# A change to a kernel

A Trainium2 kernel in Tile. Each change is traced through the code before it is run; then its result is given, and at the end why.

## The inputs

From the reference program:

~~~python
D_MODEL = 1024
BATCH = 1
SEQ = 512
DEPTH = 1
CTX_LEN = 256
GRID_W = 64
EPS = 1e-6
N_MOD = 9
D_FF = 2816
M_HEADS = 4
M_HD = 128
M_W = M_HEADS * M_HD
CONV_W = 3
CHUNK = 128
POOL_WINDOWS = (2, 4, 8, 16)
POOL_GROUPS = len(POOL_WINDOWS)
POOL_W = 512
POOL_GW = POOL_W // POOL_GROUPS
MIX_W = M_W + POOL_W
M_COLS = 3 * M_W + 4 * M_HEADS
IN_COLS = M_COLS + POOL_W
kernel_name = 'hybrid_mlstm_pool_macaron_dit'
_drawn_inputs = setup_inputs
def setup_inputs(seed: int = 0) -> dict:
    key = jax.random.key(seed)
    ks = jax.random.split(key, 24)
    nrm = lambda k, shape, s: jax.random.normal(k, shape, jnp.float32) * s
    f_base = jnp.linspace(3.0, 6.0, M_HEADS, dtype=jnp.float32)
    return {
        'x': nrm(ks[0], (BATCH, SEQ, D_MODEL), 1.0),
        'c': nrm(ks[1], (BATCH, D_MODEL), 1.0),
        'ctx': nrm(ks[2], (BATCH, CTX_LEN, D_MODEL), 1.0),
        'c_ctx': nrm(ks[3], (D_MODEL,), 1.0),
        'w_mod': nrm(ks[4], (DEPTH, D_MODEL, N_MOD * D_MODEL), D_MODEL ** -0.5),
        'b_mod': nrm(ks[5], (DEPTH, N_MOD * D_MODEL), 0.02),
        'norm_pre': 1.0 + nrm(ks[6], (DEPTH, 3, D_MODEL), 0.05),
        'norm_post': 1.0 + nrm(ks[7], (DEPTH, 3, D_MODEL), 0.05),
        'ffn_w_in': nrm(ks[8], (DEPTH, 2, D_MODEL, 2 * D_FF), D_MODEL ** -0.5),
        'ffn_w_out': nrm(ks[9], (DEPTH, 2, D_FF, D_MODEL), D_FF ** -0.5),
        'w_in': nrm(ks[10], (DEPTH, D_MODEL, IN_COLS), D_MODEL ** -0.5),
        'w_out': nrm(ks[11], (DEPTH, MIX_W, D_MODEL), MIX_W ** -0.5),
        'conv_w': nrm(ks[12], (DEPTH, CONV_W, M_W), CONV_W ** -0.5),
        'conv_b': nrm(ks[13], (DEPTH, M_W), 0.02),
        'w_q': nrm(ks[14], (DEPTH, M_HEADS, M_HD, M_HD), M_HD ** -0.5),
        'w_k': nrm(ks[15], (DEPTH, M_HEADS, M_HD, M_HD), M_HD ** -0.5),
        'i_bias': nrm(ks[16], (DEPTH, 2, M_HEADS), 0.1),
        'f_bias': f_base + nrm(ks[17], (DEPTH, 2, M_HEADS), 0.1),
        'head_norm': 1.0 + nrm(ks[18], (DEPTH, M_W), 0.05),
        'pool_w': nrm(ks[19], (DEPTH, POOL_GROUPS, POOL_GW, POOL_GW), POOL_GW ** -0.5),
        'pool_scale': 1.0 + nrm(ks[20], (DEPTH, POOL_W), 0.1),
    }
def setup_inputs(seed=0):
    import zlib
    import numpy as np
    out = dict(_drawn_inputs(seed))
    spreads = {}
    factors = {'conv_b': 4.894, 'i_bias': 8.0, 'head_norm': 4.97}
    for name, (base, spread) in spreads.items():
        noise = np.random.default_rng([zlib.crc32(name.encode()), seed]).standard_normal(out[name].shape)
        drawn = base * np.exp(spread * noise) if base else spread * noise
        out[name] = __import__('jax').numpy.asarray(drawn.astype(out[name].dtype))
    for name, factor in factors.items():
        out[name] = (out[name] * factor).astype(out[name].dtype)
    return out
~~~

## The kernel

This version passes the check below. Parts that the changes do not touch are left out, as marked.

~~~python
from contextlib import ExitStack
import concourse.bass as bass
import concourse.tile as tile
from concourse import mybir
from concourse._compat import with_exitstack
from concourse.masks import make_identity
F32 = mybir.dt.float32
F32R = mybir.dt.float32r
BF16 = mybir.dt.bfloat16
AF = mybir.ActivationFunctionType
ALU = mybir.AluOpType
PSUM = bass.MemoryType.PSUM
DRAM = bass.MemoryType.DRAM
P = 128
D = 1024
KD = D // P
DFF = 2816
NF = DFF // P
NCTX = 256
NLAT = 512
NT = NCTX + NLAT
NTT = NT // P
NH = 4
M_W = 512
GCOL = 3 * M_W
PCOL = GCOL + 16
EPS = 1e-6
# ... lines 28 to 33 stand in the diff
               pool_scale, pool_inv, out, dbg=None):
    nc = tc.nc
    V, S, G, T = nc.vector, nc.scalar, nc.gpsimd, nc.tensor
    load = nc.sync.dma_start
    dbg = dbg or {}
    const = ctx.enter_context(tc.tile_pool(name="const", bufs=1))
    ypool = ctx.enter_context(tc.tile_pool(name="ypool", bufs=1))
    wpool = ctx.enter_context(tc.tile_pool(name="wpool", bufs=8))
    rpool = ctx.enter_context(tc.tile_pool(name="rpool", bufs=4))
    spool = ctx.enter_context(tc.tile_pool(name="spool", bufs=8))
    dpool = ctx.enter_context(tc.tile_pool(name="dpool", bufs=1, space=DRAM))
    ps_a = ctx.enter_context(tc.tile_pool(name="ps_a", bufs=4, space=PSUM))
    ps_z = ctx.enter_context(tc.tile_pool(name="ps_z", bufs=2, space=PSUM))
    ps_t = ctx.enter_context(tc.tile_pool(name="ps_t", bufs=2, space=PSUM))
    def pa():
        return ps_a.tile([P, 512], F32, tag="a", name="pa")
    def pz():
        return ps_z.tile([P, 512], F32, tag="z", name="pz")
    def pt():
        return ps_t.tile([P, 512], F32, tag="t", name="pt")
    def raw():
        return rpool.tile([P, D], F32, tag="raw", name="raw")
    def small(n=8):
        return spool.tile([P, 8], F32, tag="sm", name="sm")[:, 0:n]
    def sub_to(eng, out_ap, a, b):
        eng.tensor_tensor(out=out_ap, in0=a, in1=b, op=ALU.subtract)
    def split_w(src, pool=wpool, tag="win", lo_eng=V):
        hi = pool.tile([P, D], F32R, tag=tag, name=tag + "h")
        lo = pool.tile([P, D], F32R, tag=tag, name=tag + "l")
        S.copy(hi, src)
        sub_to(lo_eng, lo, src, hi.bitcast(F32))
        return hi, lo
    def mm3(out_ap, wh, wl, xh, xl, first, last):
        T.matmul(out_ap, lhsT=wh, rhs=xh, start=first, stop=False)
        T.matmul(out_ap, lhsT=wl, rhs=xh, start=False, stop=False)
        T.matmul(out_ap, lhsT=wh, rhs=xl, start=False, stop=last)
# ... lines 70 to 73 left out
    def kc(t, n=P):
        return t.rearrange("p (k c) -> p k c", c=n)
    ident = const.tile([P, P], F32, name="ident")
    make_identity(nc, ident)
    ones_r = const.tile([P, P], F32R, name="ones_r")
    ones = const.tile([P, P], F32, name="ones")
# ... lines 80 to 95 left out
    T.transpose(out=ppc[:, 0:64], in_=prow, identity=ident[0:64, 0:64])
    pcol = const.tile([P, 64], F32, name="pcol")
    V.tensor_copy(pcol, ppc[:, 0:64])
    sc = const.tile([P, 16], F32, name="sc")
    S.activation(out=sc, in_=pcol[:, 0:16], func=AF.Silu)
# ... lines 101 to 104 left out
    def power(ms, n):
        r = small(n)
        G.tensor_tensor(out=r, in0=ms, in1=mhalf[:, 0:n], op=ALU.pow)
        return r
    def square_to(ssq, src, junk):
        S.activation(out=junk, in_=src, func=AF.Square, scale=D ** -0.5, accum_out=ssq)
    def rstd1(src, junk):
        ms = small(1)
        square_to(ms, src, junk)
        m2 = small(1)
        G.tensor_scalar(out=m2, in0=ms, scalar1=EPS, scalar2=None, op0=ALU.add)
        return power(m2, 1)
    def rstd2(halves):
        m2 = small(1)
        G.tensor_scalar(out=m2, in0=halves[:, 0:1], scalar1=halves[:, 1:2], scalar2=EPS, op0=ALU.add, op1=ALU.add)
        return power(m2, 1)
    yh = ypool.tile([P, KD, NT], F32R, name="yh")
    yl = ypool.tile([P, KD, NT], F32R, name="yl")
# ... lines 123 to 129 stand in the diff
                cs = slice(h * 512, (h + 1) * 512)
                V.scalar_tensor_tensor(out=z[:, cs], in0=z[:, cs], scalar=r, in1=gc[:, cs], op0=ALU.mult, op1=ALU.mult)
                V.tensor_add(z[:, cs], z[:, cs], xr[:, cs])
                load(store[:, cs], z[:, cs])
            return
        V.scalar_tensor_tensor(out=z, in0=z, scalar=r, in1=gc, op0=ALU.mult, op1=ALU.mult)
        V.tensor_add(z, z, xr)
        if store is not None:
            load(store, z)
        r2 = rstd1(z, junk)
# ... lines 140 to 157 stand in the diff
        load(tl, rows[key].broadcast_to([P, D]))
        return tl
    def columns(name, keys):
        n = len(keys)
        crow = spool.tile([32, P], F32, tag="crow", name="crow", bufs=1)
        for i, key in enumerate(keys):
            load(crow[8 * i:8 * i + 8, :], rows[key].rearrange("o (k p) -> (o k) p", p=P))
        p = pt()
        T.transpose(out=p[:, 0:8 * n], in_=crow[0:8 * n, :], identity=ident[0:8 * n, 0:8 * n])
# ... lines 167 to 169 left out
    class Ffn:
        def __init__(self, wi, wo_ap, tiles, c_lo, c_hi, pool, done, filler, junk):
            self.wi, self.wo_ap, self.tiles, self.c_lo, self.pool = wi, wo_ap, tiles, c_lo, pool
            self.done, self.filler, self.junk = done, filler, junk
            self.ncol = c_hi - c_lo
            self.g, self.w = {}, {}
# ... lines 176 to 193 left out
        def block(self, f, c0, n):
            qs = (pa(), pa())
            for i in range(2):
                wh, wl = self.w[f][i]
# ... lines 198 to 206 left out
        def out_g(self, fs, first, last):
            ws = []
# ... lines 209 to 213 left out
            for i, t in enumerate(self.tiles):
                halves = small(2)
                for h in range(2):
                    q = pz()
                    cols = slice(h * 512, (h + 1) * 512)
                    for j, f in enumerate(fs):
                        gh, gl = self.g[f]
                        wh, wl = ws[j]
# ... lines 222 to 231 left out
        def run(self, blocks_of, started=()):
            groups = [list(range(2 * i, min(NF, 2 * i + 2))) for i in range((NF + 1) // 2)]
            for i, gr in enumerate(groups):
# ... lines 235 to 237 left out
                if i == 0:
                    self.z = self.pool.tile([P, len(self.tiles), D], F32, tag="z", name="z", bufs=1)
                else:
                    self.out_g(groups[i - 1], i == 1, False)
            self.out_g(groups[-1], False, True)
    with ExitStack() as sx:
        pool = sx.enter_context(tc.tile_pool(name="ffn1", bufs=6))
        def m4(dt=F32):
            return pool.tile([P, D], dt, tag="m4", name="m4")
        junk = pool.tile([P, D], BF16, name="junk", bufs=1)
        chain = {}
        def done1(t, z, halves):
# ... lines 250 to 274 stand in the diff
            for ty in range(2):
# ... lines 276 to 282 stand in the diff
                        o = pr[0:4, ty * 256:(ty + 1) * 256]
                        T.matmul(o, lhsT=sc4[:, k], rhs=kc(wh, 256)[:, j], start=(k == 0), stop=False)
                        T.matmul(o, lhsT=sc4[:, k], rhs=kc(wl, 256)[:, j], start=False, stop=(k == KD - 1))
                S.copy(rowt[:, ty * 256:(ty + 1) * 256], pr[0:4, ty * 256:(ty + 1) * 256])
            pc = pt()
            for j in range(4):
                T.matmul(pc[:, 2 * j:2 * j + 2], lhsT=rowt[:, j * P:(j + 1) * P], rhs=sel4, start=True, stop=True)
            pcv = pc[:, 0:8].rearrange("p (t k s) -> p t k s", t=2, k=2)
            ks = slice(2 * q, 2 * q + 2)
            bview = pcol[:, 16:32].rearrange("p (t k) -> p t k", t=2)
            for ty in range(2):
                V.tensor_tensor(out=ab[:, ty, ks, :], in0=pcv[:, ty],
                                in1=bview[:, ty, ks].rearrange("p (k o) -> p k o", o=1).broadcast_to([P, 2, 2]),
                                op=ALU.add)
# ... lines 297 to 307 stand in the diff
                f1.weights(q)
            for f, (c0, n), qs in early:
                if q >= f:
                    f1.accumulate(f, c0, n, qs, range(0, 2 * q + 2) if q == f else range(2 * q, 2 * q + 2))
        for f, (c0, n), qs in early:
            f1.gate(f, c0, n, qs)
        f1.block(1, *blocks1[1])
        def mod_steps():
            for blk, streams in ((2, (0, 1)), (3, (0, 1)), (4, (0, 1)), (5, (0,)), (6, (0,)), (7, (0,)), (8, (0,))):
                accs = {}
                for st in streams:
# ... lines 319 to 329 left out
                for st in streams:
# ... lines 331 to 336 left out
                    for h in range(2):
                        cols = slice(h * 512, (h + 1) * 512)
# ... lines 339 to 341 left out
                        if ty == 0:
                            S.copy(res[:, cols], p)
                        elif ty == 1:
                            V.scalar_tensor_tensor(out=res[:, cols], in0=p, scalar=1.0, in1=gb[:, cols],
                                                   op0=ALU.add, op1=ALU.mult)
                        else:
                            V.scalar_tensor_tensor(out=res[:, cols], in0=p, scalar=(1.0 if j == 1 else 0.5),
                                                   in1=gb[:, cols], op0=ALU.mult, op1=ALU.mult)
                    row = dpool.tile([1, D], F32, name=f"row{blk}_{st}")
                    rows[(blk, st)] = row
                    load(row, res[0:1, :])
# ... lines 353 to 360 stand in the diff
            chain["g"] = [bc_row(m4(), (2, st)) for st in range(2)]
            cols = columns("ycol1", [(4, 0), (3, 0), (4, 1), (3, 1)])
            chain["y"] = [(cols[0], cols[1]), (cols[2], cols[3])]
        f1.run(lambda f: blocks1, started=(0, 1))
    if "y1" in dbg:
        load(dbg["y1"], yh.bitcast(F32))
    with ExitStack() as sx:
        pool = sx.enter_context(tc.tile_pool(name="mix", bufs=1))
        def h4(dt=F32):
            return pool.tile([P, D], dt, tag="h4", name="h4", bufs=HB)
        vx = pool.tile([P, NTT, NH, P + 1], F32, name="vx")
        V.memset(vx[:, :, :, P:P + 1], 1.0)
        wv = []
        for q in range(4):
            r = raw()
            load(kc(r, 512), w_in[q * 256:(q + 1) * 256, M_W:2 * M_W].rearrange("(k p) c -> p k c", p=P))
            wh, wl = split_w(r)
            wv += [(kc(wh, 512)[:, j], kc(wl, 512)[:, j]) for j in range(2)]
        for t in range(NTT):
            q = pa()
            ts = slice(t * P, (t + 1) * P)
# ... lines 382 to 387 stand in the diff
        gb = const.tile([P, 1], F32, name="gb")
        V.memset(gb, 0.0)
        for j in range(4):
            cs = GCOL + 4 * j
            load(rgv[:, :, 32 * j:32 * j + 4], w_in[:, cs:cs + 4].rearrange("(k p) c -> p k c", p=P))
            src = i_bias if j < 2 else f_bias
            load(gb[32 * j:32 * j + 4, :], src[j % 2:j % 2 + 1, :].rearrange("d h -> h d"))
        wh, wl = split_w(rg)
        wh, wl = kc(wh), kc(wl)
        R = 64
        ir, fr, tr, rst, br, dr, mu = (h4() for _ in range(7))
        for c0, n in ((0, 384), (384, 384)):
# ... lines 400 to 407 left out
        V.scalar_tensor_tensor(out=t_, in0=f_, scalar=-1.0, in1=f_, op0=ALU.mult, op1=ALU.max)
        S.activation(out=t_, in_=t_, func=AF.Exp, scale=-1.0)
        S.activation(out=t_, in_=t_, func=AF.Ln, bias=ones[0:R, 0:1], scale=1.0)
        V.scalar_tensor_tensor(out=f_, in0=f_, scalar=0.0, in1=t_, op0=ALU.min, op1=ALU.subtract)
# ... lines 412 to 418 left out
        V.tensor_tensor_scan(out=br[lo, 0:NT], data0=rst[lo, 0:NT], data1=fr[lo, 0:NT], initial=0.0,
                             op0=ALU.mult, op1=ALU.add)
        V.tensor_tensor_scan(out=br[hi, 0:NT][:, ::-1], data0=rst[hi, 0:NT][:, ::-1], data1=fr[hi, 0:NT][:, ::-1],
                             initial=0.0, op0=ALU.mult, op1=ALU.add)
# ... lines 423 to 427 left out
        V.tensor_tensor_scan(out=mu[lo, 0:NT], data0=dr[lo, 0:NT], data1=ir[lo, 0:NT], initial=0.0,
                             op0=ALU.add, op1=ALU.max)
        V.tensor_tensor_scan(out=mu[hi, 0:NCTX][:, ::-1], data0=dr[hi, 0:NCTX][:, ::-1], data1=ir[hi, 0:NCTX][:, ::-1],
                             initial=0.0, op0=ALU.add, op1=ALU.max)
        V.tensor_tensor_scan(out=mu[hi, NCTX:NT][:, ::-1], data0=dr[hi, NCTX:NT][:, ::-1],
                             data1=ir[hi, NCTX:NT][:, ::-1], initial=mu[hi, 0:1], op0=ALU.add, op1=ALU.max)
        mc = const.tile([R, 18], F32, name="mc")
# ... lines 435 to 441 left out
        V.tensor_copy(mcv[hi, 12:18], ch(mu, 32, R)[:, :, 0:1])
        V.tensor_sub(mc[:, 6:12], mc[:, 0:6], mc[:, 12:18])
        S.activation(out=mc[:, 6:12], in_=mc[:, 6:12], func=AF.Exp)
        V.tensor_sub(ch(tr), ch(ir), mcv[:, 12:18].broadcast_to([R, 6, P]))
        S.activation(out=t_, in_=t_, func=AF.Exp)
        V.tensor_copy(tr[R:2 * R, 0:NT], i_)
        LA = slice(NCTX, NT)
        V.tensor_add(br[0:R, LA], br[0:R, LA], mu[0:R, LA])
        S.activation(out=br[0:R, LA], in_=br[0:R, LA], func=AF.Exp, scale=-1.0)
        negmu = pool.tile([R, 2, NLAT], F32R, name="negmu")
# ... lines 452 to 484 stand in the diff
                        channel_multiplier=-1)
        G.affine_select(out=masks[:, 1], in_=masks[:, 1], pattern=[[-1, P]], compare_op=ALU.is_ge, fill=0.0, base=0,
                        channel_multiplier=1)
        wqk = pool.tile([P, 2, NH, P], F32, name="wqk")
        load(wqk[:, 0], w_q.rearrange("h d e -> d h e"))
# ... lines 490 to 495 stand in the diff
            S.copy(m[:, 0:512], src)
            V.tensor_sub(m[:, 512:1024], src, m[:, 0:512].bitcast(F32))
            mix[k] = m
# ... lines 499 to 522 stand in the diff
                l, r = (1, 0) if lv == 2 else (lv // 4, lv // 4)
                if lv == win:
                    m = 0
                    o = h4().rearrange("p (r c) -> p r c", c=GW)
                    G.memset(o[:, 0:4], 0.0)
                    G.memset(o[:, 12:16], 0.0)
                    dst = o[:, 4:12, :]
                else:
                    m = (win - lv) // 2
                    o = h4()[:, 0:GROWS * PW].rearrange("p (r c) -> p r c", c=PW)
                    dst = o[:, :, 8 - m:8 + GW + m]
# ... lines 534 to 536 left out
            if win <= GROWS:
                lv = 2
                while lv <= win:
                    l, r = (1, 0) if lv == 2 else (lv // 4, lv // 4)
                    m = (win - lv) // 2
                    o = h4().rearrange("p (r c) -> p r c", c=GW)
                    padd(o[:, 4 - m:12 + m], src[:, 4 - m - l:12 + m - l], src[:, 4 - m + r:12 + m + r])
                    src = o
                    lv *= 2
                tot = src[:, 4:12]
            else:
                o = h4().rearrange("p (r c) -> p r c", c=GW)
                padd(o[:, 0:4], src[:, 4:8], src[:, 8:12])
                padd(o[:, 4:6], o[:, 0:2], o[:, 2:4])
                padd(o[:, 6:7], o[:, 4:5], o[:, 5:6])
# ... lines 552 to 573 stand in the diff
            S.activation(out=u0, in_=up[:, 0:770], func=AF.Identity, scale=pcol[:, 40 + h:41 + h],
                         bias=pcol[:, 52 + h:53 + h])
            for j in (1, 2):
# ... lines 577 to 640 stand in the diff
                    cs = slice(j * P, (j + 1) * P)
                    V.tensor_scalar(out=ex[:, cs], in0=q[:, cs], scalar1=tcol[:, 2 + j, 1, d, h:h + 1], scalar2=0.0,
# ... lines 643 to 744 stand in the diff
        gc2 = pool.tile([P, D], F32, name="gc2", bufs=1)
        bc_row(gc2, (8, 0))
# ... lines 747 to 753 stand in the diff
        'conv_w', 'conv_b', 'w_q', 'w_k', 'i_bias', 'f_bias', 'head_norm', 'pool_w', 'pool_scale']
_SHAPES = {
    'x': (NLAT, D), 'c': (KD, P), 'ctx': (NCTX, D), 'c_ctx': (KD, P), 'w_mod': (D, 9 * D), 'b_mod': (9, D),
    'norm_pre': (3, D), 'norm_post': (3, D), 'ffn_w_in': (2, D, 2 * DFF), 'ffn_w_out': (2, DFF, D),
    'w_in': (D, PCOL + 512), 'w_out': (D, D), 'conv_w': (12, P), 'conv_b': (4, P), 'w_q': (4, P, P),
    'w_k': (4, P, P), 'i_bias': (2, 4), 'f_bias': (2, 4), 'head_norm': (4, P), 'pool_w': (4, P, P),
    'pool_scale': (4, P),
# ... lines 761 to 768 left out
def kernel(**inputs):
# ... lines 770 to 775 left out
    arrays, args = {}, []
    def give(name, a):
        arrays[f"in_{name}_dram"] = a
        args.append(nc.dram_tensor(f"in_{name}_dram", a.shape, _mybir.dt.from_np(a.dtype), kind="ExternalInput").ap())
# ... lines 780 to 782 left out
    args.append(nc.dram_tensor("out_0_dram", (1, NLAT, D), F32, kind="ExternalOutput").ap())
# ... lines 784 to 787 left out
~~~

## The check

Each version is built for the chip and then run in the instruction-level simulator with its race detector on. The run must end, and the outputs must be finite and agree with the reference within bounds. A version can fail by a data race, a semaphore race, a deadlock, NaN or inf, wrong values, a read of memory that it has not written, or a refusal by the build. The simulator fills memory that was never written with NaN and refuses most reads of bytes that still belong to an earlier tile. Tile gives a tile its slot at its first write; tiles of one tag take their slots in the order in which the code first writes them, while other ready work may be reordered; a deadlock over slots is found when the kernel is built.

## Change 1, to the kernel above

~~~diff
--- before.py
+++ after.py
@@ -28,6 +28,7 @@
 WINDOWS = (2, 4, 8, 16)
 GROWS, GW = 8, 64
 HB = 16
+F = (3.5, 4.0, 4.0, 3.0, 3.5)
 @with_exitstack
 def tile_layer(ctx: ExitStack, tc: tile.TileContext, x, c, ctxt, c_ctx, w_mod, b_mod, norm_pre, norm_post,
                ffn_w_in, ffn_w_out, w_in, w_out, conv_w, conv_b, w_q, w_k, i_bias, f_bias, head_norm, pool_w,
@@ -123,7 +124,7 @@
     rows = {}
     x1_d = [dpool.tile([P, D], F32, name=f"x1_{t}") for t in range(4)]
     x2_d = [dpool.tile([P, D], F32, name=f"x2_{t}") for t in range(4)]
-    def ada_tile(t, z, halves, xr, gc, store, nxt, junk):
+    def ada_tile(t, z, halves, xr, gc, store, nxt, junk, half):
         r = rstd2(halves)
         if nxt is None:
             for h in range(2):
@@ -140,18 +141,18 @@
         V.tensor_scalar_mul(xr, z, r2)
         scale, shift = nxt
         ts = slice(t * P, (t + 1) * P)
-        yf = z if store is None else raw()
         for q in range(2):
+            yf = half()
             p = pt()
             for j in range(4):
                 k = 4 * q + j
                 T.transpose(out=p[:, j * P:(j + 1) * P], in_=xr[:, k * P:(k + 1) * P], identity=ident)
             for j in range(4):
                 k = 4 * q + j
-                S.activation(out=yf[:, k * P:(k + 1) * P], in_=p[:, j * P:(j + 1) * P], func=AF.Identity,
+                S.activation(out=yf[:, j * P:(j + 1) * P], in_=p[:, j * P:(j + 1) * P], func=AF.Identity,
                              scale=scale[:, k:k + 1], bias=shift[:, k:k + 1])
             ks = slice(4 * q, 4 * q + 4)
-            ysrc = kc(yf[:, q * 512:(q + 1) * 512])
+            ysrc = kc(yf)
             S.copy(yh[:, ks, ts], ysrc)
             V.tensor_sub(yl[:, ks, ts], ysrc, yh[:, ks, ts].bitcast(F32))
     def bc_row(tl, key):
@@ -250,25 +251,30 @@
             if not chain:
                 begin_chain()
             st = 1 if t < 2 else 0
-            xr = raw()
+            xr = m4()
             load(xr, ctxt[t * P:(t + 1) * P, :] if t < 2 else x[(t - 2) * P:(t - 1) * P, :])
-            ada_tile(t, z, halves, xr, chain["g"][st], None if t < 2 else x1_d[t - 2], chain["y"][st], junk)
+            ada_tile(t, z, halves, xr, chain["g"][st], None if t < 2 else x1_d[t - 2], chain["y"][st], junk,
+                     lambda: pool.tile([P, 512], F32, tag="s", name="yf", bufs=2))
         blocks1 = ((0, 384), (384, 384))
         f1 = Ffn(ffn_w_in[0], ffn_w_out[0], range(NTT), 0, NT, pool, done1, lambda: filler(), junk)
-        xnT = pool.tile([P, KD, NT], F32, tag="z", name="xnT", bufs=1)
-        for t in range(NTT):
-            xt = m4()
-            load(xt, ctxt[t * P:(t + 1) * P, :] if t < 2 else x[(t - 2) * P:(t - 1) * P, :])
-            r = rstd1(xt, junk)
-            V.tensor_scalar_mul(xt, xt, r)
-            for q in range(2):
-                p = pt()
-                for j in range(4):
-                    k = 4 * q + j
-                    T.transpose(out=p[:, j * P:(j + 1) * P], in_=xt[:, k * P:(k + 1) * P], identity=ident)
-                S.copy(xnT[:, 4 * q:4 * q + 4, t * P:(t + 1) * P], kc(p))
+        def normalise():
+            xnT = pool.tile([P, KD, NT], F32, tag="z", name="xnT", bufs=1)
+            for t in range(NTT):
+                xt = m4()
+                load(xt, ctxt[t * P:(t + 1) * P, :] if t < 2 else x[(t - 2) * P:(t - 1) * P, :])
+                r = rstd1(xt, junk)
+                V.tensor_scalar_mul(xt, xt, r)
+                for q in range(2):
+                    p = pt()
+                    for j in range(4):
+                        k = 4 * q + j
+                        T.transpose(out=p[:, j * P:(j + 1) * P], in_=xt[:, k * P:(k + 1) * P], identity=ident)
+                    S.copy(xnT[:, 4 * q:4 * q + 4, t * P:(t + 1) * P], kc(p))
+            return xnT
         ab = const.tile([P, 2, KD, 2], F32, name="ab")
         early = [(0, blocks1[0], (pa(), pa())), (0, blocks1[1], (pa(), pa())), (1, blocks1[0], (pz(), pz()))]
+        def mod_load(r, cs, kh):
+            return load(kc(r, 256), w_mod[kh * 512:(kh + 1) * 512, cs:cs + 256].rearrange("(k p) c -> p k c", p=P))
         for q in range(4):
             pr = pt()
             rowt = spool.tile([4, 512], F32, tag="rowt", name="rowt", bufs=2)
@@ -276,7 +282,7 @@
                 for kh in range(2):
                     r = raw()
                     cs = ty * D + q * 256
-                    load(kc(r, 256), w_mod[kh * 512:(kh + 1) * 512, cs:cs + 256].rearrange("(k p) c -> p k c", p=P))
+                    last_load = mod_load(r, cs, kh)
                     wh, wl = split_w(r, pool=pool, tag="wo")
                     for j in range(4):
                         k = kh * 4 + j
@@ -297,11 +303,13 @@
             V.scalar_tensor_tensor(out=ab[:, 1, ks, :], in0=ab[:, 1, ks, :], scalar=1.0,
                                    in1=pcol[:, 32 + 2 * q:34 + 2 * q].rearrange("p (k o) -> p k o", o=1).broadcast_to([P, 2, 2]),
                                    op0=ALU.add, op1=ALU.mult)
+            if q == 0:
+                xnT = normalise()
             for k in range(2 * q, 2 * q + 2):
                 for st, c0, n in ((1, 0, NCTX), (0, NCTX, NLAT)):
                     v = xnT[:, k, c0:c0 + n]
-                    V.tensor_scalar(out=v, in0=v, scalar1=ab[:, 1, k, st:st + 1], scalar2=ab[:, 0, k, st:st + 1],
-                                    op0=ALU.mult, op1=ALU.add)
+                    S.activation(out=v, in_=v, func=AF.Identity, scale=ab[:, 1, k, st:st + 1],
+                                 bias=ab[:, 0, k, st:st + 1])
                 S.copy(yh[:, k], xnT[:, k])
                 sub_to(V, yl[:, k], xnT[:, k], yh[:, k].bitcast(F32))
             if q < 2:
@@ -353,8 +361,9 @@
                     yield
         steps = mod_steps()
         def filler():
-            for _ in range(4):
-                next(steps, None)
+            with tc.issue_after(last_load.ins):
+                for _ in range(4):
+                    next(steps, None)
         def begin_chain():
             for _ in steps:
                 pass
@@ -382,6 +391,14 @@
             for k in range(KD):
                 mm3(q, yh[:, k, ts], yl[:, k, ts], wv[k][0], wv[k][1], k == 0, k == KD - 1)
             S.copy(vx[:, t, :, 0:P], kc(q))
+        def mm(*args, **kw):
+            return tc.keep_in_program_order(T.matmul(*args, **kw))
+        def tp(**kw):
+            return tc.keep_in_program_order(T.transpose(**kw))
+        def mm3p(out_ap, wh, wl, xh, xl, first, last):
+            mm(out_ap, lhsT=wh, rhs=xh, start=first, stop=False)
+            mm(out_ap, lhsT=wl, rhs=xh, start=False, stop=False)
+            mm(out_ap, lhsT=wh, rhs=xl, start=False, stop=last)
         rg = raw()
         rgv = kc(rg)
         G.memset(rg, 0.0)
@@ -452,33 +469,6 @@
         V.tensor_scalar_mul(mu[0:R, LA], mu[0:R, LA], -1.0)
         S.copy(negmu[:, 0], mu[0:R, LA])
         V.tensor_sub(negmu[:, 1], mu[0:R, LA], negmu[:, 0].bitcast(F32))
-        tcol = pool.tile([P, 6, 2, 2, 4], F32, name="tcol")
-        for half in range(2):
-            p = pt()
-            for j in range(3):
-                T.transpose(out=p[:, j * P:(j + 1) * P], in_=tr[:, (3 * half + j) * P:(3 * half + j + 1) * P],
-                            identity=ident)
-            for a in range(2):
-                V.tensor_copy(tcol[:, 3 * half:3 * half + 3, a],
-                              p[:, 0:384].rearrange("p (c a d r) -> p c a d r", c=3, a=2, d=2)[:, :, a, :, 0:4])
-        gcol = pool.tile([P, 4, 2, 4], F32, name="gcol")
-        p = pt()
-        for j in range(4):
-            T.transpose(out=p[:, j * R:(j + 1) * R], in_=br[0:R, NCTX + j * P:NCTX + (j + 1) * P],
-                        identity=ident[0:R, 0:R])
-        V.tensor_copy(gcol, p[:, 0:4 * R].rearrange("p (c d r) -> p c d r", c=4, d=2)[:, :, :, 0:4])
-        selm = ident[0:R, 0:R].rearrange("p (d r) -> p d r", d=2)[:, :, 0:4]
-        sel = pool.tile([R, 8], F32R, name="sel")
-        bd = pool.tile([R, 8, 12], F32, name="bd")
-        for d in range(2):
-            V.tensor_copy(sel[:, 4 * d:4 * d + 4], selm[:, d])
-            V.tensor_tensor(out=bd[:, 4 * d:4 * d + 4],
-                            in0=selm[:, d].rearrange("p (r o) -> p r o", o=1).broadcast_to([R, 4, 12]),
-                            in1=mc[:, 0:12].rearrange("p (o a) -> p o a", o=1).broadcast_to([R, 4, 12]), op=ALU.mult)
-        p = pt()
-        T.matmul(p[:, 0:96], lhsT=ones[0:R, :], rhs=bd.rearrange("p a b -> p (a b)"), start=True, stop=True)
-        cs_b = pool.tile([P, 8, 12], F32, name="cs_b")
-        V.tensor_copy(cs_b.rearrange("p a b -> p (a b)"), p[:, 0:96])
         masks = pool.tile([P, 2, P], F32, name="masks")
         G.memset(masks, 1.0)
         G.affine_select(out=masks[:, 0], in_=masks[:, 0], pattern=[[1, P]], compare_op=ALU.is_ge, fill=0.0, base=0,
@@ -490,6 +480,34 @@
         load(wqk[:, 1], w_k.rearrange("h d e -> d h e"))
         wp = pool.tile([P, NH, P], F32, name="wp")
         load(wp, pool_w.rearrange("g d e -> d g e"))
+        tcol = pool.tile([P, 6, 2, 2, 4], F32, name="tcol")
+        gcol = pool.tile([P, 4, 2, 4], F32, name="gcol")
+        sel = pool.tile([R, 8], F32R, name="sel")
+        bd = pool.tile([R, 8, 12], F32, name="bd")
+        cs_b = pool.tile([P, 8, 12], F32, name="cs_b")
+        def rows_to_columns():
+            for half in range(2):
+                p = pt()
+                for j in range(3):
+                    tp(out=p[:, j * P:(j + 1) * P], in_=tr[:, (3 * half + j) * P:(3 * half + j + 1) * P],
+                                identity=ident)
+                for a in range(2):
+                    V.tensor_copy(tcol[:, 3 * half:3 * half + 3, a],
+                                  p[:, 0:384].rearrange("p (c a d r) -> p c a d r", c=3, a=2, d=2)[:, :, a, :, 0:4])
+            p = pt()
+            for j in range(4):
+                tp(out=p[:, j * R:(j + 1) * R], in_=br[0:R, NCTX + j * P:NCTX + (j + 1) * P],
+                            identity=ident[0:R, 0:R])
+            V.tensor_copy(gcol, p[:, 0:4 * R].rearrange("p (c d r) -> p c d r", c=4, d=2)[:, :, :, 0:4])
+            selm = ident[0:R, 0:R].rearrange("p (d r) -> p d r", d=2)[:, :, 0:4]
+            for d in range(2):
+                V.tensor_copy(sel[:, 4 * d:4 * d + 4], selm[:, d])
+                V.tensor_tensor(out=bd[:, 4 * d:4 * d + 4],
+                                in0=selm[:, d].rearrange("p (r o) -> p r o", o=1).broadcast_to([R, 4, 12]),
+                                in1=mc[:, 0:12].rearrange("p (o a) -> p o a", o=1).broadcast_to([R, 4, 12]), op=ALU.mult)
+            p = pt()
+            mm(p[:, 0:96], lhsT=ones[0:R, :], rhs=bd.rearrange("p a b -> p (a b)"), start=True, stop=True)
+            V.tensor_copy(cs_b.rearrange("p a b -> p (a b)"), p[:, 0:96])
         mix = {}
         def to_mix(k, src):
             m = h4(F32R)
@@ -499,24 +517,26 @@
         def project(q, wts, c0, n):
             wh, wl = wts
             for k in range(KD):
-                mm3(q[:, 0:n], wh[:, k], wl[:, k], yh[:, k, c0:c0 + n], yl[:, k, c0:c0 + n], k == 0, k == KD - 1)
-        def cols(c0):
+                mm3p(q[:, 0:n], wh[:, k], wl[:, k], yh[:, k, c0:c0 + n], yl[:, k, c0:c0 + n], k == 0, k == KD - 1)
+                yield n * 1.275e-3
+        def wcols(c0):
             wh, wl = split_w(load_cols(w_in, c0))
             return kc(wh), kc(wl)
         PW = GW + 16
+        idhs, ups, uas, ogs = {}, {}, {}, {}
+        def padd(o, a, b):
+            G.tensor_tensor(out=o, in0=a, in1=b, op=ALU.add)
         def pool_front(g):
             win = WINDOWS[g]
-            wts = cols(PCOL + g * P)
-            q = pa()
-            project(q, wts, NCTX, NLAT)
+            wts = wcols(PCOL + g * P)
             A = h4()[:, 0:GROWS * PW].rearrange("p (r c) -> p r c", c=PW)
             G.memset(A, 0.0)
-            S.copy(A[:, :, 8:8 + GW], kc(q, GW))
             idh = h4()
             inv, dh = kc(idh[:, 0:512], GW), kc(idh[:, 512:1024], GW)
             load(idh[:, 0:512], pool_inv[g:g + 1, :].broadcast_to([P, NLAT]))
-            def padd(o, a, b):
-                G.tensor_tensor(out=o, in0=a, in1=b, op=ALU.add)
+            q = pa()
+            yield from project(q, wts, NCTX, NLAT)
+            S.copy(A[:, :, 8:8 + GW], kc(q, GW))
             src = A
             lv = 2
             while lv <= win:
@@ -552,22 +572,23 @@
                 tot = o[:, 6:7, :].broadcast_to([P, GROWS, GW])
             G.tensor_tensor(out=inv, in0=tot, in1=inv, op=ALU.mult)
             G.tensor_tensor(out=dh, in0=inv, in1=A[:, :, 8:8 + GW], op=ALU.subtract)
-            return idh
-        def pool_back(g, idh):
+            idhs[g] = idh
+        def pool_back(g):
+            idh = idhs.pop(g)
             q = pz()
-            T.matmul(q, lhsT=wp[:, g], rhs=idh[:, 512:1024], start=True, stop=True)
+            mm(q, lhsT=wp[:, g], rhs=idh[:, 512:1024], start=True, stop=True)
             mf = idh[:, 0:512]
             S.activation(out=mf, in_=q, func=AF.Identity, scale=pcol[:, 60 + g:61 + g])
             to_mix(NH + g, mf)
         DKS = float(P) ** -0.5
-        def head_front(h):
-            wts = cols(h * P)
+        def head_u(h):
+            wts = wcols(h * P)
             up = h4()
             for c0, c1 in ((0, 1), (257, 259), (771, 772)):
                 V.memset(up[:, c0:c1], 0.0)
             for c0, n, o in ((0, NCTX, 1), (NCTX, NLAT, 259)):
                 q = pa()
-                project(q, wts, c0, n)
+                yield from project(q, wts, c0, n)
                 S.copy(up[:, o:o + n], q[:, 0:n])
             ua = h4()
             u0 = ua[:, 0:770]
@@ -577,64 +598,83 @@
                 V.scalar_tensor_tensor(out=u0, in0=up[:, j:j + 770], scalar=pcol[:, 40 + 4 * j + h:41 + 4 * j + h],
                                        in1=u0, op0=ALU.mult, op1=ALU.add)
             S.activation(out=u0, in_=u0, func=AF.Silu)
-            uc = [ua[:, t * P:(t + 1) * P] for t in range(2)] + [ua[:, 258 + t * P:258 + (t + 1) * P] for t in range(4)]
-            ul = ua[:, 258:770]
-            qk = h4()
-            qT, kT = qk[:, 0:512], qk[:, 512:1024]
+            uas[h] = ua
+        def out_gate(h):
+            wts = wcols(2 * M_W + h * P)
             q = pa()
-            T.matmul(q, lhsT=wqk[:, 0, h], rhs=ul, start=True, stop=True)
-            S.copy(qT, q)
-            q = pa()
-            T.matmul(q, lhsT=wqk[:, 1, h], rhs=ul, start=True, stop=True)
-            S.mul(kT, q, DKS)
-            kn = pool.tile([P, 6, P], F32, tag="kn", name="kn", bufs=2)
-            for half in range(2):
-                q = pa()
-                for j in range(3):
-                    T.matmul(q[:, j * P:(j + 1) * P], lhsT=uc[3 * half + j], rhs=wqk[:, 1, h], start=True, stop=True)
-                S.mul(kn[:, 3 * half:3 * half + 3], kc(q[:, 0:384]), DKS)
-            sm = h4()
-            q = pa()
-            for j in range(4):
-                T.matmul(q[:, j * P:(j + 1) * P], lhsT=kT[:, j * P:(j + 1) * P], rhs=qT[:, j * P:(j + 1) * P],
-                         start=True, stop=True)
-            for d in range(2):
-                V.tensor_tensor(out=kc(sm[:, d * 512:(d + 1) * 512]), in0=kc(q),
-                                in1=masks[:, d].rearrange("p (o t) -> p o t", o=1).broadcast_to([P, 4, P]),
-                                op=ALU.mult)
-            return qT, kn, sm
-        def out_gate(h):
-            wts = cols(2 * M_W + h * P)
-            q = pa()
-            project(q, wts, NCTX, NLAT)
+            yield from project(q, wts, NCTX, NLAT)
             og = pool.tile([P, 512], F32, tag="og", name="og", bufs=2)
             S.activation(out=og, in_=q, func=AF.Tanh, scale=0.5)
             V.tensor_scalar(out=og, in0=og, scalar1=0.5, scalar2=0.5, op0=ALU.mult, op1=ALU.add)
-            return og
-        def core(h, fr_):
-            qT, kn, sm = fr_
-            hm = h4()
-            hs = hm[:, 0:512]
-            for d in range(2):
-                dh = 4 * d + h
-                sd = sm[:, d * 512:(d + 1) * 512]
-                order = (0, 1, 2, 3, 4, 5) if d == 0 else (1, 0, 5, 4, 3, 2)
+            ogs[h] = og
+        queue = []
+        def fill(us):
+            while us > 0 and queue:
+                c = next(queue[0], None)
+                if c is None:
+                    queue.pop(0)
+                elif c == 0:
+                    return
+                else:
+                    us -= c
+        class Head:
+            def __init__(self, h):
+                self.h = h
+                self.st, self.qw = {}, {}
+            def queries(self):
+                h = self.h
+                ua = uas.pop(h)
+                uc = [ua[:, o:o + P] for o in (0, P, 258, 258 + P, 258 + 2 * P, 258 + 3 * P)]
+                ul = ua[:, 258:770]
+                qk = h4()
+                self.qT, self.kT = qk[:, 0:512], qk[:, 512:1024]
+                q = pa()
+                mm(q, lhsT=wqk[:, 0, h], rhs=ul, start=True, stop=True)
+                S.copy(self.qT, q)
+                q = pa()
+                mm(q, lhsT=wqk[:, 1, h], rhs=ul, start=True, stop=True)
+                S.mul(self.kT, q, DKS)
+                self.kn = pool.tile([P, 6, P], F32, tag="kn", name="kn", bufs=2)
+                for half in range(2):
+                    q = pa()
+                    for j in range(3):
+                        mm(q[:, j * P:(j + 1) * P], lhsT=uc[3 * half + j], rhs=wqk[:, 1, h], start=True, stop=True)
+                    S.mul(self.kn[:, 3 * half:3 * half + 3], kc(q[:, 0:384]), DKS)
+            def scores(self):
+                sm = h4()
+                q = pz()
+                for j in range(4):
+                    cs = slice(j * P, (j + 1) * P)
+                    mm(q[:, cs], lhsT=self.kT[:, cs], rhs=self.qT[:, cs], start=True, stop=True)
+                self.sd = [sm[:, d * 512:(d + 1) * 512] for d in range(2)]
+                for d in range(2):
+                    V.tensor_tensor(out=kc(self.sd[d]), in0=kc(q),
+                                    in1=masks[:, d].rearrange("p (o t) -> p o t", o=1).broadcast_to([P, 4, P]),
+                                    op=ALU.mult)
+                self.hm = h4()
+            def states(self, d):
+                h, dh = self.h, 4 * d + self.h
+                order = (0, 1, 2, 3, 4) if d == 0 else (1, 0, 5, 4, 3)
                 wk = h4()[:, 0:6 * P]
-                V.tensor_tensor(out=kc(wk), in0=kn, in1=tcol[:, :, 0, d, h:h + 1].broadcast_to([P, 6, P]), op=ALU.mult)
+                V.tensor_tensor(out=kc(wk), in0=self.kn, in1=tcol[:, :, 0, d, h:h + 1].broadcast_to([P, 6, P]),
+                                op=ALU.mult)
                 kv = [pt(), pt()]
+                parts = [kv[ci // 3][:, (ci % 3) * (P + 1):(ci % 3 + 1) * (P + 1)] for ci in range(5)]
                 for ci in range(5):
-                    o = kv[ci // 3][:, (ci % 3) * (P + 1):(ci % 3 + 1) * (P + 1)]
-                    T.matmul(o, lhsT=kc(wk)[:, order[ci]], rhs=vx[:, order[ci], h], start=True, stop=True)
+                    mm(parts[ci], lhsT=kc(wk)[:, order[ci]], rhs=vx[:, order[ci], h], start=True, stop=True)
                 st = pool.tile([P, 5, P + 1], F32, tag="st", name="st", bufs=2)
-                S.copy(st[:, 0], kv[0][:, 0:P + 1])
+                S.copy(st[:, 0], parts[0])
                 for ci in range(1, 5):
-                    o = kv[ci // 3][:, (ci % 3) * (P + 1):(ci % 3 + 1) * (P + 1)]
                     V.scalar_tensor_tensor(out=st[:, ci], in0=st[:, ci - 1],
-                                           scalar=cs_b[:, dh, 6 + order[ci]:7 + order[ci]], in1=o,
+                                           scalar=cs_b[:, dh, 6 + order[ci]:7 + order[ci]], in1=parts[ci],
                                            op0=ALU.mult, op1=ALU.add)
+                self.st[d] = st
+            def decays(self, d):
+                h, dh = self.h, 4 * d + self.h
                 q = pz()
-                T.matmul(q, lhsT=sel[:, dh:dh + 1].broadcast_to([R, P]), rhs=negmu[:, 0], start=True, stop=False)
-                T.matmul(q, lhsT=sel[:, dh:dh + 1].broadcast_to([R, P]), rhs=negmu[:, 1], start=False, stop=True)
+                lhs = sel[:, dh:dh + 1].broadcast_to([R, P])
+                mm(q, lhsT=lhs, rhs=negmu[:, 0], start=True, stop=False)
+                mm(q, lhsT=lhs, rhs=negmu[:, 1], start=False, stop=True)
                 eq = h4()
                 ex, qw = eq[:, 0:512], eq[:, 512:1024]
                 for j in range(4):
@@ -643,102 +683,129 @@
                                     op0=ALU.add, op1=ALU.min)
                     S.activation(out=qw[:, cs], in_=q[:, cs], func=AF.Exp, bias=cs_b[:, dh, 2 + j:3 + j], scale=1.0)
                 S.activation(out=ex, in_=ex, func=AF.Exp)
-                V.tensor_mul(sd, sd, ex)
-                V.tensor_mul(qw, qw, qT)
+                V.tensor_mul(self.sd[d], self.sd[d], ex)
+                V.tensor_mul(qw, qw, self.qT)
+                self.qw[d] = qw
+            def outputs(self, d):
+                h = self.h
+                hs, sd, qw, st = self.hm[:, 0:512], self.sd[d], self.qw[d], self.st[d]
                 dn = small(4)
-                for js, nn in ((range(0, 3), 3), (range(3, 4), 1)):
+                for j0, nn in ((0, 3), (3, 1)):
                     q = pt()
-                    j0 = js[0]
-                    for i, jj in enumerate(js):
-                        j = jj if d == 0 else 3 - jj
+                    for i in range(nn):
+                        j = j0 + i if d == 0 else 3 - j0 - i
                         cs = slice(j * P, (j + 1) * P)
                         o = q[:, i * (P + 1):(i + 1) * (P + 1)]
-                        T.matmul(o, lhsT=sd[:, cs], rhs=vx[:, 2 + j, h], start=True, stop=False)
-                        T.matmul(o, lhsT=qw[:, cs], rhs=st[:, 1 + jj], start=False, stop=True)
+                        mm(o, lhsT=sd[:, cs], rhs=vx[:, 2 + j, h], start=True, stop=False)
+                        mm(o, lhsT=qw[:, cs], rhs=st[:, 1 + j0 + i], start=False, stop=True)
                     den = q[:, 0:nn * (P + 1)].rearrange("p (c e) -> p c e", e=P + 1)[:, :, P:P + 1]
-                    gs = gcol[:, j0:j0 + nn, d, h:h + 1] if d == 0 else gcol[:, ::-1][:, j0:j0 + nn, d, h:h + 1]
+                    gs = (gcol if d == 0 else gcol[:, ::-1])[:, j0:j0 + nn, d, h:h + 1]
                     dv = dn[:, j0:j0 + nn].rearrange("p (c e) -> p c e", e=1)
                     V.scalar_tensor_tensor(out=dv, in0=den, scalar=-1.0, in1=gs, op0=ALU.mult, op1=ALU.max)
                     V.tensor_tensor(out=dv, in0=dv, in1=den, op=ALU.max)
                     V.reciprocal(dv, dv)
-                    for i, jj in enumerate(js):
-                        j = jj if d == 0 else 3 - jj
+                    for i in range(nn):
+                        j = j0 + i if d == 0 else 3 - j0 - i
                         cs = slice(j * P, (j + 1) * P)
                         o = q[:, i * (P + 1):i * (P + 1) + P]
                         if d == 0:
-                            S.mul(hs[:, cs], o, dn[:, jj:jj + 1])
+                            S.mul(hs[:, cs], o, dn[:, j0 + i:j0 + i + 1])
                         else:
-                            V.scalar_tensor_tensor(out=hs[:, cs], in0=o, scalar=dn[:, jj:jj + 1], in1=hs[:, cs],
-                                                   op0=ALU.mult, op1=ALU.add)
-            return hm
-        def head_back(h, hm, og):
-            hs, mf = hm[:, 0:512], hm[:, 512:1024]
-            ssq = small(4)
-            for j in range(4):
-                cs = slice(j * P, (j + 1) * P)
-                S.activation(out=mf[:, cs], in_=hs[:, cs], func=AF.Square, accum_out=ssq[:, j:j + 1])
-            ms = small(4)
-            G.tensor_scalar(out=ms, in0=ssq, scalar1=1.0 / P, scalar2=EPS, op0=ALU.mult, op1=ALU.add)
-            r = power(ms, 4)
-            V.tensor_tensor(out=kc(hs), in0=kc(hs), in1=r.rearrange("p (c e) -> p c e", e=1).broadcast_to([P, 4, P]),
-                            op=ALU.mult)
-            q = pz()
-            for j in range(4):
-                cs = slice(j * P, (j + 1) * P)
-                T.transpose(out=q[:, cs], in_=hs[:, cs], identity=ident)
-            V.scalar_tensor_tensor(out=mf, in0=q, scalar=pcol[:, 56 + h:57 + h], in1=og, op0=ALU.mult, op1=ALU.mult)
-            to_mix(h, mf)
-        order_g = (3, 2, 1, 0)
-        fr_q = [head_front(0)]
-        pd = {order_g[0]: pool_front(order_g[0])}
-        for h in range(NH):
-            if h + 1 < NH:
-                fr_q.append(head_front(h + 1))
-            hm = core(h, fr_q.pop(0))
-            og = out_gate(h)
-            if h + 1 < NH:
-                pd[order_g[h + 1]] = pool_front(order_g[h + 1])
-            head_back(h, hm, og)
-            pool_back(order_g[h], pd.pop(order_g[h]))
+                            V.scalar_tensor_tensor(out=hs[:, cs], in0=o, scalar=dn[:, j0 + i:j0 + i + 1],
+                                                   in1=hs[:, cs], op0=ALU.mult, op1=ALU.add)
+            def norm(self):
+                hs, mf = self.hm[:, 0:512], self.hm[:, 512:1024]
+                ssq = small(4)
+                for j in range(4):
+                    cs = slice(j * P, (j + 1) * P)
+                    S.activation(out=mf[:, cs], in_=hs[:, cs], func=AF.Square, accum_out=ssq[:, j:j + 1])
+                ms = small(4)
+                G.tensor_scalar(out=ms, in0=ssq, scalar1=1.0 / P, scalar2=EPS, op0=ALU.mult, op1=ALU.add)
+                r = power(ms, 4)
+                V.tensor_tensor(out=kc(hs), in0=kc(hs),
+                                in1=r.rearrange("p (c e) -> p c e", e=1).broadcast_to([P, 4, P]), op=ALU.mult)
+            def back(self):
+                h, hs, mf = self.h, self.hm[:, 0:512], self.hm[:, 512:1024]
+                q = pz()
+                for j in range(4):
+                    cs = slice(j * P, (j + 1) * P)
+                    tp(out=q[:, cs], in_=hs[:, cs], identity=ident)
+                V.scalar_tensor_tensor(out=mf, in0=q, scalar=pcol[:, 56 + h:57 + h], in1=ogs.pop(h),
+                                       op0=ALU.mult, op1=ALU.mult)
+                to_mix(h, mf)
+        wsh, qs0 = {}, []
+        def wout_weights(half, ks):
+            cols = slice(half * 512, (half + 1) * 512)
+            r = raw()
+            for j, k in enumerate(ks):
+                load(r[:, j * 512:(j + 1) * 512], w_out[k * P:(k + 1) * P, cols])
+            wh, wl = split_w(r)
+            for j, k in enumerate(ks):
+                wsh[(half, k)] = (kc(wh, 512)[:, j], kc(wl, 512)[:, j])
+        def zmm(q, t, k, half, first, last):
+            m = mix[k]
+            (mm3 if half else mm3p)(q, m[:, t * P:(t + 1) * P], m[:, 512 + t * P:512 + (t + 1) * P], *wsh[(half, k)], first, last)
+        KORDER = (7, 6, 0, 5, 1, 2, 4, 3)
+        def out_half0():
+            for i, k in enumerate(KORDER[:-1]):
+                if i % 2 == 0:
+                    wout_weights(0, KORDER[i:i + 2])
+                if not qs0:
+                    qs0.extend(pa() for _ in range(4))
+                while k not in mix:
+                    yield 0
+                for t in range(4):
+                    zmm(qs0[t], t, k, 0, i == 0, False)
+                    yield 0.65
+        ALL = 1e9
+        heads = [Head(h) for h in range(NH)]
+        queue += [head_u(0), pool_front(3), head_u(1)]
+        fill(ALL)
+        heads[0].queries()
+        queue += [out_gate(0), pool_front(2), head_u(2), out_gate(1), pool_front(1), head_u(3), out_gate(2), pool_front(0),
+                  out_gate(3), out_half0()]
+        rows_to_columns()
+        for h, hd in enumerate(heads):
+            if h:
+                hd.queries()
+                heads[h - 1].back()
+            fill(F[0])
+            hd.states(0)
+            hd.scores()
+            hd.decays(0)
+            hd.decays(1)
+            fill(F[1])
+            hd.states(1)
+            fill(F[2])
+            hd.outputs(0)
+            pool_back(3 - h)
+            fill(F[3])
+            hd.outputs(1)
+            hd.norm()
+            fill(F[4] if h < 3 else 9.0)
+        heads[3].back()
+        fill(ALL)
         junk = pool.tile([P, D], BF16, tag="kn", name="junk2", bufs=2)
         zt = [h4() for _ in range(4)]
         gc = bc_row(h4(), (5, 0))
         ycol2 = columns("ycol2", [(7, 0), (6, 0)])
         halves = [small(2) for _ in range(4)]
-        korder = (7, 6, 0, 5, 1, 4, 2, 3)
         for half in range(2):
             cols = slice(half * 512, (half + 1) * 512)
-            ws = {}
-            for a in range(0, 8, 2):
-                r = raw()
-                for j in range(2):
-                    k = korder[a + j]
-                    load(r[:, j * 512:(j + 1) * 512], w_out[k * P:(k + 1) * P, cols])
-                wh, wl = split_w(r)
-                for j in range(2):
-                    ws[korder[a + j]] = (kc(wh, 512)[:, j], kc(wl, 512)[:, j])
-            def zmm(q, t, k):
-                m = mix[k]
-                mm3(q, m[:, t * P:(t + 1) * P], m[:, 512 + t * P:512 + (t + 1) * P], ws[k][0], ws[k][1],
-                    k == korder[0], k == korder[-1])
-            if half == 0:
-                qs = [pa() for _ in range(4)]
-                for k in korder:
-                    for t in range(4):
-                        zmm(qs[t], t, k)
-                for t in range(4):
-                    V.tensor_copy(zt[t][:, cols], qs[t])
-                    square_to(halves[t][:, 0:1], zt[t][:, cols], junk[:, cols])
-            else:
-                for t in range(4):
-                    q = pa()
-                    for k in korder:
-                        zmm(q, t, k)
-                    V.tensor_copy(zt[t][:, cols], q)
-                    square_to(halves[t][:, 1:2], zt[t][:, cols], junk[:, cols])
+            if half:
+                for i in range(0, 8, 2):
+                    wout_weights(1, KORDER[i:i + 2])
+            for t in range(4):
+                q = pa() if half else qs0[t]
+                for k in (KORDER if half else KORDER[-1:]):
+                    zmm(q, t, k, half, half == 1 and k == KORDER[0], k == KORDER[-1])
+                V.tensor_copy(zt[t][:, cols], q)
+                square_to(halves[t][:, half:half + 1], zt[t][:, cols], junk[:, cols])
+                if half:
                     xr = raw()
                     load(xr, x1_d[t])
-                    ada_tile(t + 2, zt[t], halves[t], xr, gc, x2_d[t], ycol2, junk)
+                    ada_tile(t + 2, zt[t], halves[t], xr, gc, x2_d[t], ycol2, junk,
+                             lambda: pool.tile([P, 512], F32, tag="og", name="yf", bufs=2))
     with ExitStack() as sx:
         pool = sx.enter_context(tc.tile_pool(name="ffn2", bufs=6))
         junk = pool.tile([P, D], BF16, name="junk3", bufs=1)
@@ -747,7 +814,7 @@
         def done2(t, z, halves):
             xr = raw()
             load(xr, x2_d[t - 2])
-            ada_tile(t, z, halves, xr, gc2, out[(t - 2) * P:(t - 1) * P, :], None, junk)
+            ada_tile(t, z, halves, xr, gc2, out[(t - 2) * P:(t - 1) * P, :], None, junk, None)
         f2 = Ffn(ffn_w_in[1], ffn_w_out[1], range(2, NTT), NCTX, NT, pool, done2, lambda: None, junk)
         f2.run(lambda f: ((NCTX, 256), (NCTX + 256, 256)) if f < 2 else ((NCTX, NLAT),))
 _INS = ['x', 'c', 'ctx', 'c_ctx', 'w_mod', 'b_mod', 'norm_pre', 'norm_post', 'ffn_w_in', 'ffn_w_out', 'w_in', 'w_out',
~~~

### Trace

1. Hunks in order.
 - `F` gives the five fill budgets.
 - `ada_tile` takes `half`, so `yf` becomes a [P,512] tile, one per `q`.
 - `done1` takes `xr` from tag `m4` and `yf` from tag `s` (2 × 2 KiB).
 - xnT's construction moves into `normalise()`, called at `q == 0`. `mod_load` names the last load. The modulation of xnT moves from Vector to Scalar.
 - `filler` runs under `tc.issue_after`.
 - `mm`, `tp` and `mm3p` keep PE instructions in program order.
 - tcol, gcol, sel, bd and cs_b are filled in `rows_to_columns()`.
 - `project`, `pool_front`, `head_u` and `out_gate` become generators, drawn on by `fill`.
 - `Head` replaces `head_front`, `core` and `head_back`. Scores use `pz` instead of `pa`.
 - `out_half0` starts the output projection inside the queue, with four `pa` tiles in `qs0`.
 - The tail finishes half 0 with the last k only. `done2` passes `None` for `half`.

2. `ada_tile`: for q=0 and q=1, `yf[:, j*P:(j+1)*P]` writes j=0..3, all 512 columns, before `ysrc = kc(yf)` reads [P,4,128]. That matches `yh[:, ks, ts]`. With two slots, the third `yf` waits for the first one's two readers, which depend on nothing later. In the mix phase the tag is `og`, of the same size and two slots, and the four `ogs` are popped by the `back` calls before it. `done2` has `nxt` None, and the branch returns before `half()` is called. Every `yf` byte has its writer.

3. `xnT` is bound at `q == 0` before `v = xnT[:, k, c0:c0 + n]`. Its transposes and copy write k=0..7 over six t. Is Scalar's in-place affine legal? `ab` columns are [P,1] fp32 pointer operands for scale and bias, which ACTIVATE takes. The following `S.copy(yh[:, k], xnT[:, k])` depends on it through the same tile, and Tile supplies that wait. `normalise` takes `pt` tiles while `pr` of q=0 is already drained by `S.copy(rowt...)`, so no `pt` slot is pinned.

4. `last_load` is set by every trip over ty and kh. The filler runs only in `f1.run`, later, so the name exists. The internals of `issue_after` and `keep_in_program_order` are not printed in the kernel. The first adds an edge to an earlier load, which waits for nothing later.

5. `m4` now also holds `xr`. `chain["g"]` keeps two of the six slots and each `xr` is freed after its `ada_tile`. The `m4` uses in the left-out lines 319 to 341 cannot be counted, so no claim rests on them.

6. Names in the mix phase. `rows_to_columns()` runs before the first `states`, `decays` or `outputs`, and `tr`, `br` and `mc` are written above. Tags for `head_u(0)`, `pool_front(3)`, `head_u(1)`: each generator releases its `pa` tile with the `S.copy` after `project`, and `fill(ALL)` drains all three. At `heads[0].queries()` the four `pa` slots are free or freeing.

7. Fill costs. `project` yields `n * 1.275e-3`: 0.6528 for n=512, eight times, so 5.222. The n=256 part gives 0.3264 × 8 = 2.611. Thus `out_gate` and `pool_front` cost 5.222 each and `head_u` costs 7.834. The queue before `out_half0` holds four `out_gate`, three `pool_front` and two `head_u`: 7 × 5.222 + 2 × 7.834 = 52.22.

8. Budgets. Each of the heads 0, 1 and 2 fills 3.5 + 4.0 + 4.0 + 3.0 + 3.5 = 18.0. `while us > 0 and queue` stops only once `us` is at or below zero, so a fill spends at least its budget unless a 0 is yielded or the queue empties. Only `out_half0` yields 0. Three heads therefore ask for at least 54.0, against 52.22. Does `out_half0` begin before head 3?

9. By steps of 0.6528: 3.5 takes 6 steps, 4.0 takes 7 (six give 3.917), 3.0 takes 5. One head takes 31, two take 62. The work is 80 such steps (the n=256 steps are half size and can reduce the overshoot slightly). Head 0 covers `out_gate(0)` (8), `pool_front(2)` (16), `head_u(2)` (28). Head 1 passes `out_gate(1)` (36), `pool_front(1)` (44), `head_u(3)` (56). Head 2 starts near step 62. It uses 6 and 7 more, to 75, then `fill(F[2])` reaches 80 after about 5 and enters `out_half0`. Even with no overshoot at all, 54.0 − 52.22 = 1.78 is left for it in head 2's last fill. So it starts during h=2 either way.

10. Its first action: i=0, k=7. `wout_weights(0, (7, 6))` needs only `raw` and `win` slots. `qs0.extend(pa() for _ in range(4))` follows. `while k not in mix` does not hold it: `pool_back(3 - h)` at h=0 called `to_mix(NH + 3, ...)`, so `mix[7]` exists. Then `zmm(qs0[t], ...)` for t=0,1,2,... with 0.65 per yield. With 1.78 left, three tiles would be first written (1.95); from the middle of head 2 the remaining fills 3.0 and 3.5 write all four.

11. Release of those tiles. `ps_a` has `bufs=4`, each tile one bank. The last access of `qs0[t]` is `V.tensor_copy(zt[t][:, cols], q)` in the tail, after `zmm` with `KORDER[-1:]`, which is k=3. That reads `mix[3]`, written by `heads[3].back()`.

12. The next `pa` users: at h=3 `hd.queries()` runs `q = pa()` and `mm(q, lhsT=wqk[:, 0, h], ...)`, then three more. All four slots belong to `qs0`. `queries` of head 3 needs a slot to make `qT`, `kT` and `kn`, on which `heads[3]`'s scores, states, outputs, norm and back all rest. `mix[3]` comes from that chain, and only `mix[3]` lets the final `zmm` and the copy free a slot. The cycle closes. Could the scheduler place `queries` first? Tiles of one tag are first written in code order, `mm` and `mm3p` pin PE order as named, and `qs0` was written earlier in code. Even in the three-tile case the fourth `qs0` write would come in `fill(F[0])` after `queries`, whose `pa` tiles could then pass in turn through one slot. That case is excluded by step 9, where `out_half0` is entered in the third fill of h=2.

13. Check of the half-size steps. Only `head_u(2)` and `head_u(3)` contain them. They lie in heads 0 and 1. At worst the overshoot in a few fills drops from at most 0.65 to at most 0.33, a shift of one or two steps. Head 2 has 31 steps for about 18 to 21 remaining, leaving about 10 for `out_half0`, when four suffice to write every `qs0` tile.

14. Remaining places. `h4` has 16 slots, and at h=2 near the outputs it holds mix tiles, two idh, ua, qk, sm, hm, eq ×2 and wk, about 13, so it is not the first limit. `win` has 8 slots: `(7, 6)` and `(0, 5)` hold four. `pt`: the kv pair of `states` is drained before `outputs`. Each `start=True` in `outputs` opens disjoint column groups that close before the next opens, so clearing the bank's bits harms nothing.

15. Weighing: data and names trace cleanly, and the PSUM slot cycle on tag `a` is met on every schedule. The forecast is a deadlock over slots, to be found while building, with `heads[3].queries()` waiting for a `pa` slot held by `qs0`.

Verdict before the run: it deadlocks (chance of passing: 4 in 100).

### Result

The version deadlocked.

~~~text
DeadlockException: Deadlock detected!
Tile winh_6908 (needed by I-6910, InstTensorCopy from kernel.py::64) is waiting for a slot of tag 'win' of pool 'wpool' (bufs=8); all of that tag's slots are held by winh_6619, winh_6677, winh_6762, winh_6901, winl_6620, winl_6678, winl_6763, winl_6902.
Tile pa_6639 (needed by I-6640, InstMatmult from kernel.py::395) is waiting for a slot of tag 'a' of pool 'ps_a' (bufs=4); all of that tag's slots are held by pa_6530, pa_6531, pa_6532, pa_6533.
Tile raw_7020 (needed by I-7021, InstDMACopy from kernel.py::806) is waiting for a slot of tag 'raw' (without tag= or offset=, a tile's tag is its name) of pool 'rpool' (bufs=4); all of that tag's slots are held by raw_6905, raw_6912, raw_6919, raw_6953.
If the tiles on a line above must be live at the same time, raise bufs= for their tag or give some of them another tag.
  line 851, in kernel: with _tile.TileContext(nc) as tc:
~~~

## Trying a fix

Step 12 found this fault: `pa_6639`, written by `mm` at line 395, is the `queries` tile, and `pa_6530` to `pa_6533` are `qs0`. The repair must take those four only after `heads[3].queries()`, which pops `uas[3]`; a guard there leaves budgets and queue intact.

~~~diff
--- before.py
+++ after.py
@@ -748,4 +748,6 @@
         KORDER = (7, 6, 0, 5, 1, 2, 4, 3)
         def out_half0():
+            while NH - 1 in uas:
+                yield 0
             for i, k in enumerate(KORDER[:-1]):
                 if i % 2 == 0:
~~~

`head_u(3)` precedes `out_half0` in the queue, so `uas[3]` exists until head 3's `queries` pops it. All later `pa` writers in the mix phase are the projection and tail. The four weight pairs fill exactly the eight `win` slots, and half 1 can reuse them as half 0 finishes. At h=3 about 14 of the 16 `h4` slots are live. A fault hidden in the tail remains possible, but its counts close, so a pass is likely. Chance of passing: 88 in 100.

The patched version passed the check.

The pass bears out holding `out_half0` back until head 3's `queries` has popped `uas[3]`. It does not settle which `h4` tiles were live, and the patched version was not run on a chip. The try's "must take those four only after" is stricter than needed: three could be written earlier, since the four tiles of `queries` could then pass in turn through the remaining slot. The patch cures the fault. It gives up the output products in head 2's last three fills, so the projection starts in head 3. Appending `out_half0()` to `queue` after that `queries` call would serve as well.

## Why change 1 failed

Tiles of one tag are first written in code order, as the check states. With `bufs=4`, work that keeps four `pa` tiles may therefore first write its fourth only after the last `pa` request on which their release depends. Before the change, `qs = [pa() for _ in range(4)]` stood in the tail, behind every head, so no head's request could follow it.

On a chip. The build stops while the instructions are being ordered, so no program exists and nothing reaches a chip.

The trace in hindsight. The forecast was right. Step 12 decided it, and step 9 fixed the timing. One count is off: step 13's "leaving about 10 for `out_half0`". In full-size units head 2 starts at 62 of 80, so 18 remain. The third fill reaches 80 with 0.736 left, good for 2 yields; the fills of 3.0 and 3.5 add 5 and 6, making 13. The half-size steps do not move the start of head 2. The extra yields change nothing, as four suffice. Step 5 left the `m4` uses in left-out lines open; the patched version passed with them unchanged.

To carry over. When work that keeps every slot of a PSUM tag until a late result is interleaved into earlier stages, add up the fill budgets to find where its tiles are first written, then check whether any later stage that this result depends on still requests the same tag.
